# A change to a kernel

A Trainium2 kernel in raw Bass. Each change is traced through the code before it is run; then its result is given, and at the end why.

## The inputs

From the reference program:

~~~python
D_MODEL = 1024
BATCH = 1
SEQ = 256
DEPTH = 2
DEC_BATCH = 1
DEC_SEQ = 64
PAST_LEN = 128
CHUNK = 64
H_A = 4
DK_A = 128
DV_A = 128
CONV_W = 4
H_B = 4
DH_B = 64
BAND_CHUNKS = 8
REL_CLIP = 128
H_C = 4
DK_C = 64
DV_C = 64
ROPE_BASE = 10000.0
D_FF = 2816
EPS = 1e-6
NEG_INF = -1e30
MIX_A = H_A * DV_A
MIX_B = H_B * DH_B
MIX_C = H_C * DV_C
MIX = MIX_A + MIX_B + MIX_C
CONV_DIM = 2 * H_A * DK_A + H_A * DV_A
BAND = BAND_CHUNKS * CHUNK
IN_SIZES = (CONV_DIM, MIX_A, H_A, H_A, MIX_B, MIX_B, MIX_B, H_C * DK_C, H_C * DK_C, MIX_C, MIX_C)
IN_COLS = sum(IN_SIZES)
kernel_name = "hybrid_streaming_encoder_step"
_drawn_inputs = setup_inputs
def setup_inputs(seed: int = 0) -> dict:
    key = jax.random.key(seed)
    ks = jax.random.split(key, 32)
    f32 = jnp.float32
    nrm = lambda k, shape, scale: jax.random.normal(k, shape, f32) * scale
    band_len = min(BAND, PAST_LEN)
    dt = jnp.exp(jax.random.uniform(ks[20], (DEPTH, H_A), f32, math.log(1e-3), math.log(1e-1)))
    return {
        "x_prompt": nrm(ks[0], (BATCH, SEQ, D_MODEL), 1.0),
        "x_sample": nrm(ks[1], (DEC_BATCH, DEC_SEQ, D_MODEL), 1.0),
        "state_gdn": nrm(ks[2], (DEPTH, DEC_BATCH, H_A, DK_A, DV_A), DK_A ** -0.5),
        "state_conv": nrm(ks[3], (DEPTH, DEC_BATCH, CONV_W - 1, CONV_DIM), 1.0),
        "cache_band_k": nrm(ks[4], (DEPTH, DEC_BATCH, band_len, H_B, DH_B), 1.0),
        "cache_band_v": nrm(ks[5], (DEPTH, DEC_BATCH, band_len, H_B, DH_B), 1.0),
        "state_ret": nrm(ks[6], (DEPTH, DEC_BATCH, H_C, DK_C, DV_C), 0.5),
        "norm_ffn1": 1.0 + nrm(ks[7], (DEPTH, D_MODEL), 0.02),
        "w_ffn1_gate": nrm(ks[8], (DEPTH, D_MODEL, D_FF), D_MODEL ** -0.5),
        "w_ffn1_up": nrm(ks[9], (DEPTH, D_MODEL, D_FF), D_MODEL ** -0.5),
        "w_ffn1_down": nrm(ks[10], (DEPTH, D_FF, D_MODEL), D_FF ** -0.5),
        "norm_mix": 1.0 + nrm(ks[11], (DEPTH, D_MODEL), 0.02),
        "w_in": nrm(ks[12], (DEPTH, D_MODEL, IN_COLS), D_MODEL ** -0.5),
        "conv_w": nrm(ks[13], (DEPTH, CONV_W, CONV_DIM), CONV_W ** -0.5),
        "a_log": jnp.log(jax.random.uniform(ks[14], (DEPTH, H_A), f32, 1.0, 16.0)),
        "dt_bias": dt + jnp.log(-jnp.expm1(-dt)),
        "gdn_norm": 1.0 + nrm(ks[15], (DEPTH, DV_A), 0.02),
        "rel_bias": nrm(ks[16], (DEPTH, H_B, 2 * REL_CLIP + 1), 0.1),
        "w_out": nrm(ks[17], (DEPTH, MIX, D_MODEL), MIX ** -0.5),
        "norm_ffn2": 1.0 + nrm(ks[18], (DEPTH, D_MODEL), 0.02),
        "w_ffn2_gate": nrm(ks[19], (DEPTH, D_MODEL, D_FF), D_MODEL ** -0.5),
        "w_ffn2_up": nrm(ks[21], (DEPTH, D_MODEL, D_FF), D_MODEL ** -0.5),
        "w_ffn2_down": nrm(ks[22], (DEPTH, D_FF, D_MODEL), D_FF ** -0.5),
        "norm_final": 1.0 + nrm(ks[23], (D_MODEL,), 0.02),
    }
def setup_inputs(seed=0):
    import zlib
    import numpy as np
    out = dict(_drawn_inputs(seed))
    spreads = {}
    factors = {'norm_ffn1': 3.756,
     'gdn_norm': 22.617,
     'rel_bias': 23.104,
     'norm_ffn2': 5.332,
     'norm_final': 8.48,
     'cache_band_k': 3.996,
     'cache_band_v': 3.036}
    for name, (base, spread) in spreads.items():
        noise = np.random.default_rng([zlib.crc32(name.encode()), seed]).standard_normal(out[name].shape)
        drawn = base * np.exp(spread * noise) if base else spread * noise
        out[name] = jnp.asarray(drawn.astype(out[name].dtype))
    for name, factor in factors.items():
        out[name] = (out[name] * factor).astype(out[name].dtype)
    return out
~~~

## The kernel

This version passes the check below. Parts that the changes do not touch are left out, as marked.

~~~python
from contextlib import ExitStack
import math
import numpy as np
import concourse.bass as bass
from concourse import mybir
F32 = mybir.dt.float32
F32R = mybir.dt.float32r
ACT = mybir.ActivationFunctionType
ALU = mybir.AluOpType
AX_X = mybir.AxisListType.X
P = 128
DEPTH, D_MODEL, D_FF = 2, 1024, 2816
SEQ, DEC = 256, 64
T = SEQ + DEC
PAST = 128
EPS = 1e-6
NEG = -1e30
KD = D_MODEL // P
KF = D_FF // P
NJ = KF // 2
H = 4
CONV_W, CONV_DIM = 4, 1536
CB = CONV_DIM // P
IN_COLS = 3848
TAIL0 = 2048
REL = 257
PAD = CONV_W - 1
UPW = PAD + SEQ + PAD + DEC
CW = UPW - PAD
TILES = [(0, 0, 128), (128, 128, 128), (256, 256 + PAD, 64)]
LN_EXP = "natural_log_exp_and_others"
RAW, SPLIT = 3, 2
SLOT = 2048
DOWN_K = KF // 2
U_FFN = 2 * NJ + 2 * KD
U_FFN1, U_IN, U_OUT, U_FFN2 = 0, U_FFN, U_FFN + 16, U_FFN + 20
UNITS = 2 * U_FFN + 20
assert UNITS % RAW == 0
R_F1, R_MIX, R_F2, R_CONV, R_GDN, R_STATE, R_FINAL = 0, 8, 16, 24, 72, 73, 109
NPAR = 117
G_ROW = {"f1": R_F1, "mix": R_MIX, "f2": R_F2, "fin": R_FINAL}
BUFFERS = ("vb", "kt", "aT", "Vt", "U", "Us", "Vn", "Ysb", "lm")
PAR_LOADS = 7
FIRST_CONSTS = 2 * P + 2
IN_UNITS = [("conv", 2, 512), ("tail", 0, TAIL0), ("conv", 3, 768), ("conv", 0, 0), ("conv", 1, 256),
            ("conv", 4, 1024), ("conv", 5, 1280), ("qb", 0, 2056), ("kb", 0, 2312), ("vb", 0, 2568),
            ("qc", 0, 2824), ("kc", 0, 3080), ("vc", 0, 3336), ("gc", 0, 3592), ("z", 0, 1536),
            ("z", 1, 1792)]
UNIT_OF = {unit[:2]: n for n, unit in enumerate(IN_UNITS)}
TAIL = UNIT_OF["tail", 0]
CONV_SEQ = [i for kind, i, _ in IN_UNITS if kind == "conv"]
CONV_POS = {i: at for at, i in enumerate(CONV_SEQ)}
PARTS = 4
HB, QB = 64, 32
LEVELS = {t: [s for s in (2, 4, 8, 16, 32, 64) if s < L] for t, (_, _, L) in enumerate(TILES)}
def work(text):
    return [tuple(int(x) if x.isdigit() else x for x in word.split(":")) for word in text.split()]
PE_WORK = work("""
# ... lines 59 to 72 left out
ACT_WORK = work("""
# ... lines 74 to 82 left out
DVE_WORK = work("""
# ... lines 84 to 94 left out
POOL_WORK = work("""
# ... lines 96 to 98 left out
def ranks(*orders):
    out = {}
    for order in orders:
        seen = {}
        for step in order:
            seen[step[0]] = seen.get(step[0], 0) + 1
            out[step] = seen[step[0]]
    return out
RANK = ranks(PE_WORK, ACT_WORK, DVE_WORK, POOL_WORK)
SPLIT_ORDER = (4, 5, 6, 7, 0, 1, 2, 3)
LO_SLOT = {4: 6, 5: 7, 6: 0, 7: 1, 0: 2, 1: 3, 2: 4, 3: 5}
PER_TILE = ("vt", "D", "G", "QK", "kt", "T1", "Y", "Z", "kS", "vn", "o", "Su", "on", "btok", "ctok", "cqk", "oC", "R",
            "eD", "lm", "t1", "y", "as", "ktv", "vtv", "vnv", "osq", "Suv", "rno", "btv", "oCv", "ug",
            "lmx", "U", "W", "z", "aT", "qs", "kSv", "og", "zg", "ctv", "cqv", "qd", "Rv")
def small_uses():
    yield ("stat", 0)
    for s in PE_WORK:
        if s == ("stat",):
            yield ("stat", 1)
        elif s[0] not in ("part", "proj"):
            yield s
    yield ("stat", 2)
STORES = 10
USE = {key: (i % 4, i // 4) for i, key in enumerate(small_uses())}
Y_BANKS = (0, 1, 4, 5, 6, 7)
BANK_USES = [sum(k == n for k, _ in USE.values()) for n in range(4)]
def unit_cols(u):
    if u == U_IN + TAIL:
        return KD * P
    return DOWN_K * P if any(u0 + 2 * NJ <= u < u0 + U_FFN for u0 in (U_FFN1, U_FFN2)) else SLOT
PER_LAYER = dict(hh_f1=8, hl_f1=8, sq_f1=8, sum_f1=7, hh_mix=8, hl_mix=8, sq_mix=8, sum_mix=7, hh_f2=8, hl_f2=8, sq_f2=4,
                 sum_f2=4, o_hi_done=8, o_lo_done=8, rstd_done=3, gate_normed=22, gate_silu=22, gate_scaled=22,
                 product=22, act_hi_done=22, act_lo_done=22, x_ffn1=8, x_out=4, x_ffn2=8, hi_half=16, lo_half=16,
                 unit_out=16, pads_zero=1, state_kept=6, tap0_done=6, conv_done=12, last_kept=6, silu_done=6, sq2_done=4,
# ... lines 133 to 170 left out
    for L in (128, 64):
        parts[f"gk{L}"] = (np.exp(lg[None, :] * (L - 1.0 - i[:, None])) * 0.125).astype(f)
        parts[f"gl{L}"] = np.stack([np.exp(lg[2 * b + i // 64] * L) for b in range(2)], 1).astype(f)
    at, n = {}, 0
    for k, v in parts.items():
        at[k] = (n, v.shape[1])
        n += v.shape[1]
    return np.concatenate(list(parts.values()), 1), at
def build(nc, x_prompt, x_sample, state_gdn, state_conv, cache_k, cache_v, state_ret, norm_ffn1, w_g1, w_u1, w_d1,
          norm_mix, w_in, conv_w, a_log, dt_bias, gdn_norm, rel_bias, w_out, norm_ffn2, w_g2, w_u2, w_d2,
          norm_final, consts, y_prompt, y_sample, p_gdn, p_conv, p_k, p_v, p_ret, s_gdn, s_conv, s_k, s_v, s_ret):
    _, CAT = constants()
    ctx = ExitStack()
    with ctx:
        def sb(name, shape, dt=F32):
            return ctx.enter_context(nc.sbuf_tensor(name, shape, dt))
        def sem(name):
            return ctx.enter_context(nc.semaphore(name))
        bias_row = nc.dram_tensor("bias_row", (H, 384), F32, kind="Internal")
        bias_copies = nc.dram_tensor("bias_copies", (P, H, 384), F32, kind="Internal")
        cst = sb("cst", [P, consts.shape[1]])
        xT = sb("xT", [P, KD, T])
        with ExitStack() as late:
            yg = late.enter_context(nc.sbuf_tensor("yg", [P, KD, T], F32))
        hh = sb("hh", [P, KD, T], F32R)
        hl = sb("hl", [P, KD, T], F32R)
        raw = sb("raw", [P, RAW, SLOT])
        whi = sb("whi", [P, SPLIT, SLOT], F32R)
        wlo = sb("wlo", [P, SPLIT, SLOT], F32R)
        tmp = sb("tmp", [P, 8, CW])
        rstd = sb("rstd", [P, T])
        par_all = sb("par_all", [P, DEPTH, NPAR])
        bias = sb("bias", [P, H, 256])
# ... lines 204 to 209 left out
        spare = sb("spare", [P, 6])
        rs = sb("rs", [P, 3])
        with ExitStack() as ffn:
            act_hi = ffn.enter_context(nc.sbuf_tensor("act_hi", [P, KF, T], F32R))
            act_lo = ffn.enter_context(nc.sbuf_tensor("act_lo", [P, KF, T], F32R))
            gs = ffn.enter_context(nc.sbuf_tensor("gs", [P, 2, T], F32))
            prod = ffn.enter_context(nc.sbuf_tensor("prod", [P, 2, T], F32))
        with ExitStack() as ends:
            tok = ends.enter_context(nc.sbuf_tensor("tok", [P, 3, D_MODEL], F32))
            parrow = ends.enter_context(nc.sbuf_tensor("parrow", [NPAR, DEPTH, P], F32))
        with ExitStack() as shared:
            up = shared.enter_context(nc.sbuf_tensor("up", [P, 4, UPW], F32))
        with ExitStack() as shared:
            z = shared.enter_context(nc.sbuf_tensor("z", [P, 4, T], F32))
        sb("up_rest", [P, 4 * UPW])
        with ExitStack() as mixed:
            mixed.enter_context(nc.sbuf_tensor("q_rows", [P, 4 * CW + 8], F32))
            o_hi = mixed.enter_context(nc.sbuf_tensor("o_hi", [P, KD, T], F32R))
        qkv = sb("qkv", [P, CB, CW])
        with ExitStack() as mixed:
            o_lo = mixed.enter_context(nc.sbuf_tensor("o_lo", [P, KD, T], F32R))
# ... lines 231 to 239 left out
        GX, AX, RX, G, NDR, ND, ED = 0, 2, 4, 6, 7, 8, 9
        rn = sb("rn", [P, 2, CW])
        edl = sb("edl", [P, 3, H])
        def square(buf, at=0, n=P):
            return buf.rearrange("p h l -> p (h l)")[:, at:at + H * n].rearrange("p (h l) -> p h l", h=H)
        B = []
# ... lines 246 to 256 left out
        def both(Vn, L):
            v = square(Vn, 0, DEC).rearrange("p h l -> p (h l)").rearrange("p (a h l) -> p a h l", a=2, h=H)
            return v[0:L, 0], v[0:L, 1]
        def joined(Vn):
            return square(Vn, H * DEC, DEC)[0:HB]
        def quarters(L):
            return [slice(QB * c, QB * c + QB) for c in range(L // QB)]
# ... lines 264 to 279 left out
        psum = ctx.enter_context(nc.psum_tensor("psum", [P, 8, 512], F32))
        def C(name, rows=P, cols=None):
            at, n = CAT[name]
            return cst[0:rows, at:at + (cols or n)]
        landed = [sem(f"landed{i}") for i in range(RAW)]
        hi_done = sem("hi_done")
        lo_done = sem("lo_done")
        unit_used = sem("unit_used")
        par_loaded = sem("par_loaded")
        par_turned = sem("par_turned")
        gate_loaded = sem("gate_loaded")
        state_loaded = sem("state_loaded")
        cache_loaded = sem("cache_loaded")
        row_loaded = sem("row_loaded")
# ... lines 294 to 297 left out
        marks = {n: sem(n) for n in PER_LAYER}
        def marks_of(layer):
            def S(name, n):
                return marks[name], layer * PER_LAYER[name] + n
            return S
        STEP = {n: sem(n) for n in ("act_step", "dve_step", "pool_step")}
        filled = [sem(f"filled{i}") for i in range(4)]
        drained = [sem(f"drained{i}") for i in range(4)]
        END = {n: sem(n) for n in ("hh_fin", "sq_fin", "sum_fin", "y_turned", "token_stat", "rs_done", "y_act", "y_dve",
                                   "y_stored")}
        ident_loaded = sem("ident_loaded")
        consts_loaded = sem("consts_loaded")
        x_loaded = sem("x_loaded")
        x_turned = sem("x_turned")
        x_in = sem("x_in")
        def small(key):
            return psum[:, 4 + USE[key][0], :]
        def banks_of(layer):
            def use(key):
                k, n = USE[key]
                return k, layer * BANK_USES[k] + n
            def open_bank(pe, key):
                k, n = use(key)
                if n:
                    pe.wait_ge(drained[k], n)
            def fill(ins, key):
                ins.then_inc(filled[USE[key][0]], 1)
            def wait_filled(eng, key):
                k, n = use(key)
                eng.wait_ge(filled[k], n + 1)
            def wait_drained(eng, key):
                k, n = use(key)
                eng.wait_ge(drained[k], n + 1)
            return open_bank, fill, wait_filled, wait_drained
        class Engine:
            def __init__(self, eng, step):
                self.eng, self.step, self.done = eng, STEP[step], 0
                self.layer, self.counts = 0, {}
            def next_layer(self):
                assert all(n == (self.layer + 1) * PER_LAYER[name] for name, n in self.counts.items()), self.counts
                self.layer += 1
                return self
            def do(self, ins, name=None):
                if name is None:
                    self.done += 1
                    ins.then_inc(self.step, 1)
                    self.eng.wait_ge(self.step, self.done)
                    return
                self.counts[name] = self.counts.get(name, 0) + 1
                ins.then_inc(marks[name], 1)
                self.eng.wait_ge(marks[name], self.counts[name])
            def drain(self, ins, key):
                k, n = USE[key]
                ins.then_inc(drained[k], 1)
                self.eng.wait_ge(drained[k], self.layer * BANK_USES[k] + n + 1)
        def in_turn(eng, first, blocks, last, body):
            for n in range(first):
                body(n, 0)
            assert (blocks - first - last) % 2 == 0
            if blocks - first - last:
                with eng.Fori(0, (blocks - first - last) // 2) as i:
                    body(first, i)
                    body(first + 1, i)
            for n in range(blocks - last, blocks):
                body(n, 0)
        def pairs_of(L):
            return [(slice(HB * a, HB * a + QB), slice(HB * a + QB, HB * a + HB)) for a in range(L // HB)]
        def convs_done(i):
            return max(RANK["conv", i, c] for c in range(2))
        def column(layer, at):
            return par_all[:, layer, at:at + 1]
        def rows_of(n):
            return rstd[:, None, :].to_broadcast([P, n, T])
        block = ctx.enter_context(nc.Block())
        @block.sync
        def _(sp):
            def load(layer, u, src):
                sp.wait_ge(lo_done, layer * UNITS + u + 1)
                n = src.shape[1] * src.shape[2]
                dst = raw[:, u % RAW, 0:n].rearrange("p (k c) -> p k c", k=src.shape[1])
                sp.dma_start(dst, src).then_inc(landed[u % RAW], 16)
            def view(w, layer, row0, rows, col, cols):
                return w[layer, row0:row0 + rows, col:col + cols].rearrange("(k p) c -> p k c", p=P)
            def ffn_units(layer, u0, wg, wu, wd):
                for j in range(NJ):
                    load(layer, u0 + 2 * j, view(wg, layer, 0, D_MODEL, j * 256, 256))
                    load(layer, u0 + 2 * j + 1, view(wu, layer, 0, D_MODEL, j * 256, 256))
                for b in range(KD):
                    for r in range(2):
                        load(layer, u0 + 2 * NJ + 2 * b + r, view(wd, layer, r * DOWN_K * P, DOWN_K * P, b * P, P))
            for t in range(2):
                sp.dma_start(tok[:, t, :], x_prompt[0, t * P:(t + 1) * P, :]).then_inc(x_loaded, 16)
            sp.dma_start(tok[0:DEC, 2, :], x_sample[0]).then_inc(x_loaded, 16)
            for layer in range(DEPTH):
                ffn_units(layer, U_FFN1, w_g1, w_u1, w_d1)
                for n, (kind, _, col) in enumerate(IN_UNITS):
                    load(layer, U_IN + n, view(w_in, layer, 0, D_MODEL, col, P if kind == "tail" else 256))
                for d in range(4):
                    load(layer, U_OUT + d, view(w_out, layer, 0, D_MODEL, d * 256, 256))
                ffn_units(layer, U_FFN2, w_g2, w_u2, w_d2)
            for t, (_, _, L) in enumerate(TILES):
                r0 = 64 if t == 2 else 0
                for half, done in ((0, "y_act"), (1, "y_dve")):
                    sp.wait_ge(END[done], t + 1)
                    cols = slice(half * 512, half * 512 + 512)
                    dst = y_sample[0, :, cols] if t == 2 else y_prompt[0, t * P:(t + 1) * P, cols]
                    sp.dma_start(dst, tok[r0:r0 + L, t, cols]).then_inc(END["y_stored"], 16)
            sp.wait_ge(END["y_stored"], 6 * 16)
        @block.gpsimd
        def _(pool):
            pool.memset(spare[:, 3:4], 0.0).then_inc(lo_done, RAW)
            pool.wait_ge(lo_done, RAW)
            pool.memset(spare[:, 4:5], 0.0).then_inc(unit_used, SPLIT)
            pool.wait_ge(unit_used, SPLIT)
            def idle(n):
                return pool.tensor_tensor(spare[:, n:n + 1], C("eps"), C("eps"), ALU.add)
            def add_squares(me, S, src, dst, last):
                for k in range(1, last + 1):
                    pool.wait_ge(*S(src, k + 1))
                    me.do(pool.tensor_tensor(tmp[:, 0, 0:T], tmp[:, 0, 0:T], tmp[:, k, 0:T], ALU.add), dst)
            for layer in range(DEPTH):
                S = marks_of(layer)
                open_bank, fill, wait_filled, wait_drained = banks_of(layer)
                me = Engine(pool, "pool_step") if layer == 0 else me.next_layer()
                one = slice(layer, layer + 1)
                add_squares(me, S, "sq_f1", "sum_f1", KD - 1)
                if layer:
                    pool.wait_ge(*marks_of(layer - 1)("x_out", 1))
                pool.wait_ge(*S("gate_silu", 1))
                if layer == 0:
                    pool.dma_start(cst[:, FIRST_CONSTS:], consts[:, FIRST_CONSTS:]).then_inc(consts_loaded, 16)
# ... lines 429 to 443 left out
                me.do(pool.tensor_scalar(row[:, 0:P], C("ones", H), row[:, P:P + 1], None, ALU.mult))
# ... lines 445 to 458 left out
                def store(dst, src):
                    nonlocal stores
                    pool.dma_start(dst, src).then_inc(stored, 16)
                    stores += 16
                for step in POOL_WORK:
# ... lines 464 to 478 left out
                    elif kind == "ug":
                        L = TILES[t][2]
# ... lines 481 to 520 left out
                for d in (1, 2, 3):
                    pool.wait_ge(*S("sq_f2", d + 1))
                    me.do(pool.tensor_tensor(tmp[:, 0:2, 0:T], tmp[:, 0:2, 0:T], tmp[:, 2 * d:2 * d + 2, 0:T], ALU.add),
                          "sum_f2")
# ... lines 525 to 527 left out
            for k in range(1, KD - 1):
                pool.wait_ge(END["sq_fin"], k + 1)
                pool.tensor_tensor(tmp[:, 0, 0:T], tmp[:, 0, 0:T], tmp[:, k, 0:T], ALU.add).then_inc(END["sum_fin"], 1)
                pool.wait_ge(END["sum_fin"], k)
        @block.tensor
        def _(pe):
            def products(layer, u, i, nk, nb, hi, lo, banks, k0=0, start=True, stop=True, before=None, slot=None):
                pe.wait_ge(lo_done, layer * UNITS + 4 * i + u + 1 + RAW)
                s, width = u % SPLIT, nb * P
                for k in range(nk):
                    if before:
                        before(k)
                    for b in range(nb):
                        out = psum[:, banks[b], 0:T]
                        at = k * width + b * P
                        wh, wl = whi[:, s, at:at + P], wlo[:, s, at:at + P]
                        pe.matmul(out, wh, hi[:, k0 + k, :], start=start and k == 0, stop=False)
                        pe.matmul(out, wh, lo[:, slot[k] if slot else k0 + k, :], start=False, stop=False)
                        mm = pe.matmul(out, wl, hi[:, k0 + k, :], start=False, stop=stop and k == nk - 1)
                mm.then_inc(unit_used, 1)
            def statistics(i, summed, n):
                key = ("stat", i)
                open_bank(pe, key)
                pe.wait_ge(*S(summed, n))
                fill(pe.matmul(small(key)[:, 0:T], C("ones"), tmp[:, 0, 0:T], start=True, stop=True), key)
            def ffn_products(layer, u0, f, ready, stat):
                x_done = "x_ffn2" if f else "x_ffn1"
                last = f == 1 and layer == DEPTH - 1
                def gate_up(n, i):
                    u = u0 + 2 * n
                    if n:
                        pe.wait_ge(*S("gate_normed", NJ * f + 2 * i + n))
                    products(layer, u, i, KD, 2, hh, hl, (2 * f, 2 * f + 1), before=None if n else ready)
                    if n == 0:
                        statistics(*stat)
                        if f:
                            pe.wait_ge(*S("x_out", 4))
                    else:
                        pe.wait_ge(*S("product", NJ * f + 2 * i + n))
                    products(layer, u + 1, i, KD, 2, hh, hl, (2 - 2 * f, 3 - 2 * f))
                def act_ready(k0):
                    return lambda k: pe.wait_ge(*S("act_lo_done", NJ * f + (k0 + k) // 2 + 1))
                def down(n, i):
                    u = u0 + 2 * NJ + 2 * n
                    if n == 0:
                        pe.wait_ge(*S("gate_normed", NJ * f + NJ))
                    if n >= 2:
                        pe.wait_ge(*S(x_done, 2 * i + n - 1))
                    products(layer, u, i, DOWN_K, 1, act_hi, act_lo, (2 * f + n % 2,), stop=False,
                             before=None if n else act_ready(0))
                    products(layer, u + 1, i, DOWN_K, 1, act_hi, act_lo, (2 * f + n % 2,), k0=DOWN_K, start=False,
                             before=None if n else act_ready(DOWN_K))
                    if last and n:
                        turn_out(n - 1)
                in_turn(pe, 1, NJ, 0, gate_up)
                in_turn(pe, KD if last else 2, KD, 0 if last else 2, down)
            def turn_out(k):
                pe.wait_ge(END["hh_fin"], k + 1)
                for t, c0 in enumerate((0, P, T - P)):
                    mm = turn(psum[:, Y_BANKS[2 * t + k // 4], (k % 4) * P:(k % 4 + 1) * P], yg[:, k, c0:c0 + P])
                mm.then_inc(END["y_turned"], 1)
            keys_normed = max(RANK["nk", h] for h in range(H, 2 * H))
            def heads(key, L, width, lhs, rhs):
                bank = small(key)
                for h in range(H):
                    mm = pe.matmul(bank[0:L, h * width:(h + 1) * width], lhs(h), rhs(h), start=True, stop=True)
                fill(mm, key)
            def turn(out, src):
                n = src.shape[0]
                return pe.transpose(out, src, C("ident", n, n))
            pe.wait_ge(ident_loaded, 16)
            pe.wait_ge(par_loaded, PAR_LOADS * 16)
            for n in range(DEPTH):
                turn(psum[:, 6 + n, 0:NPAR], parrow[:, n, :]).then_inc(par_turned, 1)
            pe.wait_ge(x_loaded, 48)
            for k in range(KD):
                if k == 6:
                    pe.wait_ge(par_turned, DEPTH + 1)
                for t, (c0, _, L) in enumerate(TILES):
                    mm = turn(psum[:, k, c0:c0 + L], tok[0:L, t, k * P:(k + 1) * P])
                mm.then_inc(x_turned, 1)
            for layer in range(DEPTH):
                S = marks_of(layer)
                open_bank, fill, wait_filled, wait_drained = banks_of(layer)
                if layer == 0:
                    pe.wait_ge(x_in, 2)
                ffn_products(layer, U_FFN1, 0, lambda k: pe.wait_ge(*S("hl_f1", k + 1)), (0, "sum_f1", KD - 1))
                pe.wait_ge(consts_loaded, 16)
                for step in PE_WORK:
                    kind, t = step[0], (step[1] if len(step) > 1 else None)
                    if kind == "part":
# ... lines 619 to 624 left out
                        if t and (part == parts // 2 or t == TAIL):
                            pe.wait_ge(lo_done, layer * UNITS + U_IN + t + 1 + RAW)
                        elif t and part == 0:
                            pe.wait_ge(*S("lo_half", t - (t >= TAIL)))
                        for k in range(part * ks, part * ks + ks):
                            if t == 0:
                                pe.wait_ge(*S("hl_mix", k + 1))
                                if k == 0:
                                    pe.wait_ge(lo_done, layer * UNITS + U_IN + 1 + RAW)
                            for b in range(nb):
                                out = psum[:, 2 - 2 * (t % 2) + b, 0:T]
# ... lines 636 to 640 left out
                        if part == parts - 1:
                            mm.then_inc(unit_used, 1)
                        continue
                    if kind == "proj":
                        at = step[2]
                        if at == 0:
                            pe.wait_ge(lo_done, layer * UNITS + U_OUT + t + 1 + RAW)
                            pe.wait_ge(*S("unit_out", RANK["out", 14 + t]))
                        pe.wait_ge(*S("o_lo_done", at + 1))
# ... lines 650 to 906 left out
        def _(act):
            A = act.activation
            def split_hi(layer, u):
                if u == UNITS:
                    layer, u = layer + 1, 0
                if layer == DEPTH:
                    return
                n = unit_cols(u)
                act.wait_ge(landed[u % RAW], (layer * (UNITS // RAW) + u // RAW + 1) * 16)
                act.wait_ge(unit_used, layer * UNITS + u + 1)
                ins = A(whi[:, u % SPLIT, 0:n], raw[:, u % RAW, 0:n], ACT.Copy)
                ins.then_inc(hi_done, 1)
                act.wait_ge(hi_done, layer * UNITS + u + 1)
            def split_hi_half(layer, u, c, me):
                act.wait_ge(landed[u % RAW], (layer * (UNITS // RAW) + u // RAW + 1) * 16)
                act.wait_ge(unit_used, layer * UNITS + u + 1)
                cols = slice(c * SLOT // 2, (c + 1) * SLOT // 2)
                ins = A(whi[:, u % SPLIT, cols], raw[:, u % RAW, cols], ACT.Copy)
                if c == 0 and u != U_IN + TAIL:
                    me.do(ins, "hi_half")
                else:
                    ins.then_inc(hi_done, 1)
                    act.wait_ge(hi_done, layer * UNITS + u + 1)
            def rsqrt(dst, src, scale, me, key, name, extra=0.0):
                me.drain(A(dst, src, ACT.Ln, bias=C("eps"), scale=scale), key)
                me.do(A(dst, dst, ACT.Exp, bias=extra, scale=-0.5), name)
            def scaled_hi(layer, norm, k, dst, ins_done):
                ins_done(A(dst[:, k, :], xT[:, k, :], ACT.Copy, scale=column(layer, G_ROW[norm] + k)))
            def squares(k, n, ins_done):
                ins_done(A(tmp[:, k:k + n, 0:T], xT[:, k:k + n, :], ACT.Square))
            def marked(me, name):
                return lambda ins: me.do(ins, name)
            def ended(name, value):
                def ins_done(ins):
                    ins.then_inc(END[name], 1)
                    act.wait_ge(END[name], value)
                return ins_done
            def statistics(i, me):
                key = ("stat", i)
                wait_filled(act, key)
                rsqrt(rstd[:, :], small(key)[:, 0:T], 1.0 / D_MODEL, me, key, "rstd_done")
            def ffn(layer, u0, f, stat, norm, me):
                def act_hi_of(n):
                    act.wait_ge(*S("product", NJ * f + n + 1))
                    me.do(A(act_hi[:, 2 * n:2 * n + 2, :], prod[:, :, :], ACT.Copy), "act_hi_done")
                def next_input(n):
                    act.wait_ge(*S("x_ffn2" if f else "x_ffn1", n + 1))
                    if norm == "fin":
                        scaled_hi(layer, norm, n, yg, ended("hh_fin", n + 1))
                        squares(n, 1, ended("sq_fin", n + 1))
                    else:
                        scaled_hi(layer + (norm == "f1"), norm, n, hh, marked(me, "hh_" + norm))
                        squares(n, 1, marked(me, "sq_" + norm))
                for n in range(NJ):
                    split_hi(layer, u0 + 2 * n + 1)
                    if n:
                        act_hi_of(n - 1)
                    else:
                        statistics(stat, me)
                    split_hi(layer, u0 + 2 * n + 2)
                    act.wait_ge(*S("gate_normed", NJ * f + n + 1))
# ... lines 968 to 976 left out
                    split_hi(layer, u + 2)
                next_input(KD - 1)
            act.dma_start(cst[:, 0:FIRST_CONSTS], consts[:, 0:FIRST_CONSTS]).then_inc(ident_loaded, 16)
            for w, at, n in ((norm_ffn1, R_F1, 8), (norm_mix, R_MIX, 8), (norm_ffn2, R_F2, 8), (gdn_norm, R_GDN, 1)):
                act.dma_start(parrow[at:at + n, :, :], w.rearrange("a (b p) -> b a p", p=P)).then_inc(par_loaded, 16)
            act.dma_start(parrow[R_CONV:R_CONV + 4 * CB, :, :], conv_w.rearrange("a j (b p) -> (j b) a p", p=P)
                          ).then_inc(par_loaded, 16)
            act.dma_start(parrow[R_STATE:R_STATE + PAD * CB, :, :],
                          state_conv.rearrange("a e j (b p) -> (e j b) a p", p=P)).then_inc(par_loaded, 16)
            act.dma_start(parrow[R_FINAL:R_FINAL + 8, :, :],
                          norm_final.rearrange("(b p) -> b p", p=P)[:, None, :].to_broadcast([8, DEPTH, P])
                          ).then_inc(par_loaded, 16)
            act.wait_ge(par_turned, DEPTH + 1)
            me = Engine(act, "act_step")
            for k in range(KD):
                act.wait_ge(x_in, k + 1)
                scaled_hi(0, "f1", k, hh, marked(me, "hh_f1"))
                squares(k, 1, marked(me, "sq_f1"))
                if k == 3:
                    split_hi(0, 0)
            act.preload_act_table_set(LN_EXP)
            for layer in range(DEPTH):
                S = marks_of(layer)
                open_bank, fill, wait_filled, wait_drained = banks_of(layer)
# ... lines 1001 to 1202 left out
                def next_rows(d):
                    act.wait_ge(*S("x_out", d + 1))
                    for k in (2 * d, 2 * d + 1):
                        scaled_hi(layer, "f2", k, hh, marked(me, "hh_f2"))
                    squares(2 * d, 2, marked(me, "sq_f2"))
# ... lines 1208 to 1226 left out
        def _(dve):
            V = dve
            def split_lo(layer, u):
                if u == UNITS:
                    layer, u = layer + 1, 0
                if layer == DEPTH:
                    return
                n, s = unit_cols(u), u % SPLIT
                dve.wait_ge(hi_done, layer * UNITS + u + 1)
                V.tensor_tensor(wlo[:, s, 0:n], raw[:, u % RAW, 0:n], whi[:, s, 0:n].bitcast(F32),
                                ALU.subtract).then_inc(lo_done, 1)
                dve.wait_ge(lo_done, layer * UNITS + u + 1 + RAW)
            def split_lo_half(layer, u, c, me):
                cols = slice(c * SLOT // 2, (c + 1) * SLOT // 2)
                s = u % SPLIT
                half = c == 0 and u != U_IN + TAIL
                if half:
                    dve.wait_ge(*marks_of(layer)("hi_half", u - U_IN - (u >= U_IN + TAIL)))
                else:
                    dve.wait_ge(hi_done, layer * UNITS + u + 1)
                ins = V.tensor_tensor(wlo[:, s, cols], raw[:, u % RAW, cols], whi[:, s, cols].bitcast(F32), ALU.subtract)
                if half:
                    me.do(ins, "lo_half")
                else:
                    ins.then_inc(lo_done, 1)
                    dve.wait_ge(lo_done, layer * UNITS + u + 1 + RAW)
            def wait_products(layer, u):
                dve.wait_ge(unit_used, layer * UNITS + u + 1 + SPLIT)
            def scaled_lo(layer, norm, k, me):
                dve.wait_ge(*marks_of(layer)("hh_" + norm, k + 1))
                me.do(V.scalar_tensor_tensor(hl[:, k, :], xT[:, k, :], column(layer, G_ROW[norm] + k),
                                             hh[:, k, :].bitcast(F32), ALU.mult, ALU.subtract), "hl_" + norm)
            def ffn(layer, u0, f, norm, me):
                def product_of(n):
                    wait_products(layer, u0 + 2 * n + 1)
                    me.do(V.tensor_tensor(prod[:, :, :], gs[:, :, :], psum[:, 2 - 2 * f:4 - 2 * f, 0:T], ALU.mult), "product")
                def act_lo_of(n):
                    dve.wait_ge(*S("act_hi_done", NJ * f + n + 1))
                    me.do(V.tensor_tensor(act_lo[:, 2 * n:2 * n + 2, :], prod[:, :, :],
                                          act_hi[:, 2 * n:2 * n + 2, :].bitcast(F32), ALU.subtract), "act_lo_done")
                def update(n):
                    wait_products(layer, u0 + 2 * NJ + 2 * n + 1)
                    me.do(V.scalar_tensor_tensor(xT[:, n, :], psum[:, 2 * f + n % 2, 0:T], 0.5, xT[:, n, :], ALU.mult, ALU.add),
                          "x_ffn2" if f else "x_ffn1")
                def next_lo(n):
                    if norm != "fin":
                        scaled_lo(layer + (norm == "f1"), norm, n, me)
                for n in range(NJ):
# ... lines 1275 to 1278 left out
                    if n:
                        act_lo_of(n - 1)
                    else:
                        dve.wait_ge(*S("rstd_done", 1 + 2 * f))
                    wait_products(layer, u)
                    me.do(V.tensor_tensor(gs[:, :, :], psum[:, 2 * f:2 * f + 2, 0:T], rows_of(2), ALU.mult), "gate_normed")
                    split_lo(layer, u + 2)
# ... lines 1286 to 1298 left out
                update(KD - 1)
                next_lo(KD - 1)
            me = Engine(dve, "dve_step")
            dve.wait_ge(par_turned, DEPTH)
            V.tensor_copy(par_all[:, :, :], psum[:, 6:6 + DEPTH, 0:NPAR]).then_inc(par_turned, 1)
            dve.wait_ge(par_turned, DEPTH + 1)
            for k in range(KD):
                dve.wait_ge(x_turned, k + 1)
                V.tensor_copy(xT[:, k, :], psum[:, k, 0:T]).then_inc(x_in, 1)
                dve.wait_ge(x_in, k + 1)
                if k:
                    scaled_lo(0, "f1", k - 1, me)
                if k == 4:
                    split_lo(0, 0)
            scaled_lo(0, "f1", KD - 1, me)
            for layer in range(DEPTH):
                S = marks_of(layer)
                open_bank, fill, wait_filled, wait_drained = banks_of(layer)
# ... lines 1317 to 1325 left out
                for step in DVE_WORK:
# ... lines 1327 to 1336 left out
                    elif kind == "out":
                        wait_products(layer, U_IN + t)
                        if t == 0:
                            dve.wait_ge(*S("rstd_done", 2))
                        what, i, _ = IN_UNITS[t]
                        src = psum[:, 2 - 2 * (t % 2):4 - 2 * (t % 2), 0:T]
# ... lines 1343 to 1567 left out
                def residual(d):
                    wait_products(layer, U_OUT + d)
                    x = xT[:, 2 * d:2 * d + 2, :]
                    me.do(V.tensor_tensor(x, psum[:, 2 - 2 * (d % 2):4 - 2 * (d % 2), 0:T], x, ALU.add), "x_out")
                def next_rows(d):
                    for k in (2 * d, 2 * d + 1):
                        scaled_lo(layer, "f2", k, me)
# ... lines 1575 to 1591 left out
_INS = ["x_prompt", "x_sample", "state_gdn", "state_conv", "cache_band_k", "cache_band_v", "state_ret", "norm_ffn1",
        "w_ffn1_gate", "w_ffn1_up", "w_ffn1_down", "norm_mix", "w_in", "conv_w", "a_log", "dt_bias", "gdn_norm",
        "rel_bias", "w_out", "norm_ffn2", "w_ffn2_gate", "w_ffn2_up", "w_ffn2_down", "norm_final"]
_OUTS = [(1, SEQ, D_MODEL), (1, DEC, D_MODEL),
# ... lines 1596 to 1599 left out
def kernel(**inputs):
# ... lines 1601 to 1607 left out
    for name, a in arrays.items():
        args.append(nc.dram_tensor(name, a.shape, mybir.dt.from_np(a.dtype), kind="ExternalInput").ap())
    for i, shape in enumerate(_OUTS):
        args.append(nc.dram_tensor(f"out_{i}", shape, F32, kind="ExternalOutput").ap())
# ... lines 1612 to 1615 left out
~~~

## The check

Each version is built for the chip and then run in the instruction-level simulator with its race detector on. The run must end, and the outputs must be finite and agree with the reference within bounds. A version can fail by a data race, a semaphore race, a deadlock, NaN or inf, wrong values, a read of memory that it has not written, or a refusal by the build. The simulator fills memory that was never written with NaN and refuses most reads of bytes that still belong to an earlier tile.

## Change 1, to the kernel above

~~~diff
--- before.py
+++ after.py
@@ -40,7 +40,7 @@
 NPAR = 117
 G_ROW = {"f1": R_F1, "mix": R_MIX, "f2": R_F2, "fin": R_FINAL}
 BUFFERS = ("vb", "kt", "aT", "Vt", "U", "Us", "Vn", "Ysb", "lm")
-PAR_LOADS = 7
+PAR_LOADS = 6
 FIRST_CONSTS = 2 * P + 2
 IN_UNITS = [("conv", 2, 512), ("tail", 0, TAIL0), ("conv", 3, 768), ("conv", 0, 0), ("conv", 1, 256),
             ("conv", 4, 1024), ("conv", 5, 1280), ("qb", 0, 2056), ("kb", 0, 2312), ("vb", 0, 2568),
@@ -126,7 +126,7 @@
     if u == U_IN + TAIL:
         return KD * P
     return DOWN_K * P if any(u0 + 2 * NJ <= u < u0 + U_FFN for u0 in (U_FFN1, U_FFN2)) else SLOT
-PER_LAYER = dict(hh_f1=8, hl_f1=8, sq_f1=8, sum_f1=7, hh_mix=8, hl_mix=8, sq_mix=8, sum_mix=7, hh_f2=8, hl_f2=8, sq_f2=4,
+PER_LAYER = dict(hh_f1=8, hl_f1=8, sq_f1=0, sum_f1=0, hh_mix=8, hl_mix=8, sq_mix=8, sum_mix=7, hh_f2=8, hl_f2=8, sq_f2=4,
                  sum_f2=4, o_hi_done=8, o_lo_done=8, rstd_done=3, gate_normed=22, gate_silu=22, gate_scaled=22,
                  product=22, act_hi_done=22, act_lo_done=22, x_ffn1=8, x_out=4, x_ffn2=8, hi_half=16, lo_half=16,
                  unit_out=16, pads_zero=1, state_kept=6, tap0_done=6, conv_done=12, last_kept=6, silu_done=6, sq2_done=4,
@@ -287,6 +287,10 @@
         unit_used = sem("unit_used")
         par_loaded = sem("par_loaded")
         par_turned = sem("par_turned")
+        first_hi = sem("first_hi")
+        first_lo = sem("first_lo")
+        token_rs = sem("token_rs")
+        spread_rs = sem("spread_rs")
         gate_loaded = sem("gate_loaded")
         state_loaded = sem("state_loaded")
         cache_loaded = sem("cache_loaded")
@@ -409,19 +413,26 @@
             pool.wait_ge(lo_done, RAW)
             pool.memset(spare[:, 4:5], 0.0).then_inc(unit_used, SPLIT)
             pool.wait_ge(unit_used, SPLIT)
+            pool.memset(rs[:, :], 1.0).then_inc(token_rs, 1)
+            pool.wait_ge(token_rs, 1)
             def idle(n):
                 return pool.tensor_tensor(spare[:, n:n + 1], C("eps"), C("eps"), ALU.add)
             def add_squares(me, S, src, dst, last):
                 for k in range(1, last + 1):
                     pool.wait_ge(*S(src, k + 1))
                     me.do(pool.tensor_tensor(tmp[:, 0, 0:T], tmp[:, 0, 0:T], tmp[:, k, 0:T], ALU.add), dst)
+            pool.wait_ge(ident_loaded, 16)
+            pool.wait_ge(token_rs, 6)
+            for t, (_, _, L) in enumerate(TILES):
+                pool.tensor_scalar(tmp[0:L, t, 0:L], C("ident", L, L), rs[0:L, t:t + 1], None, ALU.mult).then_inc(spread_rs, 1)
+                pool.wait_ge(spread_rs, t + 1)
             for layer in range(DEPTH):
                 S = marks_of(layer)
                 open_bank, fill, wait_filled, wait_drained = banks_of(layer)
                 me = Engine(pool, "pool_step") if layer == 0 else me.next_layer()
                 one = slice(layer, layer + 1)
-                add_squares(me, S, "sq_f1", "sum_f1", KD - 1)
                 if layer:
+                    add_squares(me, S, "sq_f1", "sum_f1", KD - 1)
                     pool.wait_ge(*marks_of(layer - 1)("x_out", 1))
                 pool.wait_ge(*S("gate_silu", 1))
                 if layer == 0:
@@ -532,7 +543,8 @@
         @block.tensor
         def _(pe):
             def products(layer, u, i, nk, nb, hi, lo, banks, k0=0, start=True, stop=True, before=None, slot=None):
-                pe.wait_ge(lo_done, layer * UNITS + 4 * i + u + 1 + RAW)
+                if layer or u:
+                    pe.wait_ge(lo_done, layer * UNITS + 4 * i + u + 1 + RAW)
                 s, width = u % SPLIT, nb * P
                 for k in range(nk):
                     if before:
@@ -545,6 +557,17 @@
                         pe.matmul(out, wh, lo[:, slot[k] if slot else k0 + k, :], start=False, stop=False)
                         mm = pe.matmul(out, wl, hi[:, k0 + k, :], start=False, stop=stop and k == nk - 1)
                 mm.then_inc(unit_used, 1)
+            def token_statistics():
+                pe.wait_ge(par_loaded, PAR_LOADS * 16)
+                pe.wait_ge(x_in, KD)
+                for m in range(DEPTH):
+                    mm = turn(psum[:, 6 + m, 0:NPAR], parrow[:, m, :])
+                mm.then_inc(par_turned, 1)
+                key = ("stat", 0)
+                for t, (c0, _, L) in enumerate(TILES):
+                    pe.wait_ge(spread_rs, t + 1)
+                    mm = pe.matmul(small(key)[:, c0:c0 + L], C("ones", L), tmp[0:L, t, 0:L], start=True, stop=True)
+                fill(mm, key)
             def statistics(i, summed, n):
                 key = ("stat", i)
                 open_bank(pe, key)
@@ -558,13 +581,16 @@
                     if n:
                         pe.wait_ge(*S("gate_normed", NJ * f + 2 * i + n))
                     products(layer, u, i, KD, 2, hh, hl, (2 * f, 2 * f + 1), before=None if n else ready)
+                    opening = layer == 0 and f == 0 and n == 0
                     if n == 0:
-                        statistics(*stat)
+                        if not opening:
+                            statistics(*stat)
                         if f:
                             pe.wait_ge(*S("x_out", 4))
                     else:
                         pe.wait_ge(*S("product", NJ * f + 2 * i + n))
-                    products(layer, u + 1, i, KD, 2, hh, hl, (2 - 2 * f, 3 - 2 * f))
+                    products(layer, u + 1, i, KD, 2, hh, hl, (2 - 2 * f, 3 - 2 * f),
+                             before=(lambda k: token_statistics() if k == 3 else None) if opening else None)
                 def act_ready(k0):
                     return lambda k: pe.wait_ge(*S("act_lo_done", NJ * f + (k0 + k) // 2 + 1))
                 def down(n, i):
@@ -596,13 +622,11 @@
                 n = src.shape[0]
                 return pe.transpose(out, src, C("ident", n, n))
             pe.wait_ge(ident_loaded, 16)
-            pe.wait_ge(par_loaded, PAR_LOADS * 16)
-            for n in range(DEPTH):
-                turn(psum[:, 6 + n, 0:NPAR], parrow[:, n, :]).then_inc(par_turned, 1)
-            pe.wait_ge(x_loaded, 48)
+            pe.wait_ge(x_loaded, 64)
+            turn(psum[:, 7, 0:KD], parrow[R_F1:R_F1 + KD, 0, :]).then_inc(par_turned, 1)
             for k in range(KD):
-                if k == 6:
-                    pe.wait_ge(par_turned, DEPTH + 1)
+                if k == 7:
+                    pe.wait_ge(par_turned, 2)
                 for t, (c0, _, L) in enumerate(TILES):
                     mm = turn(psum[:, k, c0:c0 + L], tok[0:L, t, k * P:(k + 1) * P])
                 mm.then_inc(x_turned, 1)
@@ -611,7 +635,11 @@
                 open_bank, fill, wait_filled, wait_drained = banks_of(layer)
                 if layer == 0:
                     pe.wait_ge(x_in, 2)
-                ffn_products(layer, U_FFN1, 0, lambda k: pe.wait_ge(*S("hl_f1", k + 1)), (0, "sum_f1", KD - 1))
+                def first_ready(k):
+                    pe.wait_ge(*S("hl_f1", k + 1))
+                    if layer == 0:
+                        pe.wait_ge(*((first_lo, k + 1) if k < KD - 1 else (lo_done, 1 + RAW)))
+                ffn_products(layer, U_FFN1, 0, first_ready, (0, "sum_f1", KD - 1))
                 pe.wait_ge(consts_loaded, 16)
                 for step in PE_WORK:
                     kind, t = step[0], (step[1] if len(step) > 1 else None)
@@ -961,6 +989,11 @@
                     split_hi(layer, u0 + 2 * n + 1)
                     if n:
                         act_hi_of(n - 1)
+                    elif layer == 0 and f == 0:
+                        key = ("stat", 0)
+                        wait_filled(act, key)
+                        me.do(A(rstd[:, :], small(key)[:, 0:T], ACT.Copy), "rstd_done")
+                        me.drain(A(spare[:, 2:3], small(key)[:, 0:1], ACT.Copy), key)
                     else:
                         statistics(stat, me)
                     split_hi(layer, u0 + 2 * n + 2)
@@ -977,8 +1010,9 @@
                     split_hi(layer, u + 2)
                 next_input(KD - 1)
             act.dma_start(cst[:, 0:FIRST_CONSTS], consts[:, 0:FIRST_CONSTS]).then_inc(ident_loaded, 16)
-            for w, at, n in ((norm_ffn1, R_F1, 8), (norm_mix, R_MIX, 8), (norm_ffn2, R_F2, 8), (gdn_norm, R_GDN, 1)):
-                act.dma_start(parrow[at:at + n, :, :], w.rearrange("a (b p) -> b a p", p=P)).then_inc(par_loaded, 16)
+            for w, at, n, loaded in ((norm_ffn1, R_F1, 8, x_loaded), (norm_mix, R_MIX, 8, par_loaded),
+                                     (norm_ffn2, R_F2, 8, par_loaded), (gdn_norm, R_GDN, 1, par_loaded)):
+                act.dma_start(parrow[at:at + n, :, :], w.rearrange("a (b p) -> b a p", p=P)).then_inc(loaded, 16)
             act.dma_start(parrow[R_CONV:R_CONV + 4 * CB, :, :], conv_w.rearrange("a j (b p) -> (j b) a p", p=P)
                           ).then_inc(par_loaded, 16)
             act.dma_start(parrow[R_STATE:R_STATE + PAD * CB, :, :],
@@ -986,15 +1020,33 @@
             act.dma_start(parrow[R_FINAL:R_FINAL + 8, :, :],
                           norm_final.rearrange("(b p) -> b p", p=P)[:, None, :].to_broadcast([8, DEPTH, P])
                           ).then_inc(par_loaded, 16)
-            act.wait_ge(par_turned, DEPTH + 1)
+            act.preload_act_table_set(LN_EXP)
             me = Engine(act, "act_step")
+            act.wait_ge(ident_loaded, 16)
+            act.wait_ge(x_loaded, 64)
+            act.wait_ge(unit_used, SPLIT)
+            act.wait_ge(token_rs, 1)
+            quarters_of = lambda x: x.rearrange("p (a b) -> p a b", a=4)
+            def token_squares(t, L):
+                A(tmp[0:L, 4:8, 0:256], quarters_of(tok[0:L, t, :]), ACT.Square, accum_out=rs[0:L, t:t + 1]
+                  ).then_inc(token_rs, 1)
+                act.wait_ge(token_rs, t + 2)
+            token_squares(0, P)
+            act.wait_ge(par_turned, 2)
             for k in range(KD):
-                act.wait_ge(x_in, k + 1)
-                scaled_hi(0, "f1", k, hh, marked(me, "hh_f1"))
-                squares(k, 1, marked(me, "sq_f1"))
-                if k == 3:
-                    split_hi(0, 0)
-            act.preload_act_table_set(LN_EXP)
+                act.wait_ge(x_turned, k + 1)
+                me.do(A(hh[:, k, :], psum[:, k, 0:T], ACT.Copy, scale=column(0, G_ROW["f1"] + k)), "hh_f1")
+                if k == 0:
+                    act.wait_ge(landed[0], 16)
+                done, count = (first_hi, k + 1) if k < KD - 1 else (hi_done, 1)
+                A(whi[:, 0, k * 256:k * 256 + 256], raw[:, 0, k * 256:k * 256 + 256], ACT.Copy).then_inc(done, 1)
+                act.wait_ge(done, count)
+                if k in (2, 5):
+                    token_squares(k // 2, TILES[k // 2][2])
+            A(rs[:, :], rs[:, :], ACT.Ln, bias=C("eps"), scale=1.0 / D_MODEL).then_inc(token_rs, 1)
+            act.wait_ge(token_rs, 5)
+            A(rs[:, :], rs[:, :], ACT.Exp, scale=-0.5).then_inc(token_rs, 1)
+            act.wait_ge(token_rs, 6)
             for layer in range(DEPTH):
                 S = marks_of(layer)
                 open_bank, fill, wait_filled, wait_drained = banks_of(layer)
@@ -1279,6 +1331,9 @@
                     if n:
                         act_lo_of(n - 1)
                     else:
+                        if layer == 0 and f == 0:
+                            dve.wait_ge(par_turned, 3)
+                            me.do(V.tensor_copy(par_all[:, :, :], psum[:, 6:6 + DEPTH, 0:NPAR]))
                         dve.wait_ge(*S("rstd_done", 1 + 2 * f))
                     wait_products(layer, u)
                     me.do(V.tensor_tensor(gs[:, :, :], psum[:, 2 * f:2 * f + 2, 0:T], rows_of(2), ALU.mult), "gate_normed")
@@ -1299,18 +1354,26 @@
                 update(KD - 1)
                 next_lo(KD - 1)
             me = Engine(dve, "dve_step")
-            dve.wait_ge(par_turned, DEPTH)
-            V.tensor_copy(par_all[:, :, :], psum[:, 6:6 + DEPTH, 0:NPAR]).then_inc(par_turned, 1)
-            dve.wait_ge(par_turned, DEPTH + 1)
-            for k in range(KD):
+            def first_lo_part(k):
+                done, value = (first_hi, k + 1) if k < KD - 1 else (hi_done, 1)
+                dve.wait_ge(done, value)
+                part = slice(k * 256, k * 256 + 256)
+                done, value = (first_lo, k + 1) if k < KD - 1 else (lo_done, 1 + RAW)
+                V.tensor_tensor(wlo[:, 0, part], raw[:, 0, part], whi[:, 0, part].bitcast(F32), ALU.subtract).then_inc(done, 1)
+                dve.wait_ge(done, value)
+            def copy_x(k):
                 dve.wait_ge(x_turned, k + 1)
                 V.tensor_copy(xT[:, k, :], psum[:, k, 0:T]).then_inc(x_in, 1)
                 dve.wait_ge(x_in, k + 1)
-                if k:
-                    scaled_lo(0, "f1", k - 1, me)
-                if k == 4:
-                    split_lo(0, 0)
-            scaled_lo(0, "f1", KD - 1, me)
+            dve.wait_ge(par_turned, 1)
+            V.tensor_copy(par_all[:, 0, 0:KD], psum[:, 7, 0:KD]).then_inc(par_turned, 1)
+            dve.wait_ge(par_turned, 2)
+            for k in range(KD):
+                dve.wait_ge(*marks_of(0)("hh_f1", k + 1))
+                me.do(V.scalar_tensor_tensor(hl[:, k, :], psum[:, k, 0:T], column(0, G_ROW["f1"] + k),
+                                             hh[:, k, :].bitcast(F32), ALU.mult, ALU.subtract), "hl_f1")
+                copy_x(k)
+                first_lo_part(k)
             for layer in range(DEPTH):
                 S = marks_of(layer)
                 open_bank, fill, wait_filled, wait_drained = banks_of(layer)
~~~

### Trace

1. Hunks in order.
 - `PAR_LOADS` goes from 7 to 6. `sq_f1` and `sum_f1` become 0 per layer.
 - Four semaphores are added: `first_hi`, `first_lo`, `token_rs`, `spread_rs`.
 - Pool: memset of `rs`, then three diagonals into `tmp[:,0..2]`. The layer 0 `add_squares` goes.
 - PE: `products` skips its wait at layer 0, u=0. `token_statistics` (banks 6, 7, 4) runs inside unit 1. The opening turn becomes one transpose into bank 7, and `x_loaded` is awaited to 64.
 - PE: `first_ready` adds `first_lo`/`lo_done` waits.
 - ACT: a Copy of the statistic into `rstd`, norm_ffn1 counted on `x_loaded`, token squares, `hh` from PSUM, unit 0 split in eight parts.
 - DVE: a late full `par_all` copy, `hl` from PSUM, eight low parts.

2. DMA counts. `x_loaded` receives three token loads and norm_ffn1, 4*16 = 64. `par_loaded` receives norm_mix, norm_ffn2, gdn_norm, conv, state and final, 6*16 = 96 = `PAR_LOADS * 16`. Every wait asks for the full total, so no DMA in flight can fill another's count, the hazard that the Trainium skill's DMA page describes when transfers share a semaphore.

3. Does zero per layer break `next_layer`'s assertion? On Pool, layer 0 no longer makes `sum_f1`, so the name is absent from `counts`. On ACT, the layer step is in unprinted lines; the passing kernel has `hh_f1` at 8 before layer 0 and 16 after layer 0's `next_input`, so the assertion with 8 would not hold there, and `next_layer` is not what steps it. The zero for `sq_f1` therefore meets no assertion there. In layer 1, `S("sq_f1", k+1)` is 0+k+1, met by the 8 marks at the end of layer 0; `S("sum_f1", 7)` is 7, met by Pool's seven adds. Counts agree.

4. `par_turned`. PE increments to 1 after the turn into `psum[:, 7, 0:KD]`. DVE waits 1, copies, makes 2. ACT waits 2, and PE waits 2 at k=7 before overwriting bank 7. The third increment comes from `token_statistics` after `pe.wait_ge(x_in, KD)`, hence after DVE's. Each value has one possible source.

5. Opening loop, k=0. ACT waits `x_turned` 1 and writes `hh[:,0]` from bank 0; DVE waits `hh_f1` 1, then reads bank 0 twice. ACT and DVE never meet in one bank, since DVE's read follows ACT's completed one. k=3: ACT in bank 3, DVE there only after mark 4, PE in a later bank. k=7: bank 7 was freed by `par_turned` 2. The `scalar_tensor_tensor` has one PSUM tensor (`psum[:, k]`), one SBUF tensor and a pointer scalar, within the limit of one PSUM tensor input the Trainium skill's PSUM page gives.

6. Unit 0 split. Part k covers columns k*256 to k*256+256, matching `at = k * width + b * P` with width 256. ACT marks `first_hi` 1..7, then `hi_done` 1; DVE marks `first_lo` 1..7, then `lo_done` 4. PE for k<7 waits `first_lo` k+1, and at k=7 waits `1 + RAW` = 4, so the skipped wait in `products` is replaced part by part. Could DVE's `lo_done` increment precede Pool's `RAW`? ACT waits `unit_used >= SPLIT`, which Pool makes after its own `lo_done` wait, so the order holds. SP reloads slot 0 for u=3 at `lo_done` 4, after every reader.

7. PE banks after the turns. Unit 0 writes banks 0, 1 after `x_in` 2, which follows the last DVE reads there. Unit 1 writes 2, 3 after `lo_done` 5; DVE has passed `copy_x(7)` by then. `token_statistics` takes `("stat", 0)` = bank 4 and banks 6, 7 after `x_in` 8. The open accumulations in banks 2, 3 are untouched, as first-matmul clearing is per bank.

8. Token statistics data. `token_rs`: Pool 1, squares 2, 3 (k=2, t=1), 4 (k=5, t=2), Ln 5, Exp 6. Tile 2 fills rows 0..63 only; rows 64..127 of column 2 hold Pool's 1.0, so Ln reads no unwritten byte. Squares write `tmp[:,4:8,0:256]`, within CW=323; Pool writes `tmp[:,0..2]`, so no overlap. The diagonals are `tmp[0:L, t, 0:L]`, and ones of `[L,128]` times the diagonal spreads each token's value over 128 partitions at columns 0, 128, 256. All 320 columns of bank 4 are written. The three starts in one bank clear only bits, and the groups use disjoint columns. `rs` is (sum/1024 + eps)^-0.5, what `rsqrt` formed.

9. Is there a cycle? PE at unit 1, k=3 needs Pool, which needs `token_rs` 6, from ACT before its layer loop. PE enters unit 1 with `lo_done` 5, needing ACT's `split_hi(..., 1)`, printed before the wait on `("stat", 0)`. DVE's `split_lo` of unit 1 falls in partly left out `ffn` lines; the printed tail splits only u+2, after `gate_normed`, so unit 1 belongs before the branch that waits `par_turned` 3. Nothing closes a cycle.

10. Late `parrow` reads. `parrow` and `tok` share space with `act_hi` and the mixer buffers. `act_hi_of(0)` waits `product` 1, after all of unit 1. Pool's mixer loads wait `gate_silu` 1, which follows `gate_normed`, `rstd_done` and the bank 4 fill issued after the turns; matmuls complete in program order per the Trainium skill's TensorE page. ACT's reads of `tok` end before `token_rs` 4.

11. Late `par_all` copy. It rewrites columns 0..7 with the same values after all `hh_f1` marks, so ACT is no longer reading. Other columns first matter at the mix norm, after `x_ffn1`, or on Pool after `gate_silu`; both follow this `me.do`. Banks 6, 7 are next filled in the mixer, after `gate_normed`.

12. Statistic readout. ACT copies bank 4 into `rstd`, marks `rstd_done` 1, then drains with a one-column Copy into `spare[:, 2:3]`. `drained[0]` becomes 1 as before. No other user of `spare` column 2 is in the printed lines; Pool's memsets use 3 and 4. The total of semaphores cannot be formed from printed lines either; it grows by four.

13. Weighing. The riskiest new access is PE's read of `wlo[:, 0]` without the unit wait; `pe.wait_ge(*((first_lo, k + 1) if k < KD - 1 else (lo_done, 1 + RAW)))` closes it. The late `parrow` turns close through `product` and `gate_silu`. No fault was found in the printed lines, so a pass is forecast, with the residue in `spare` and the semaphore total.

Verdict before the run: it passes the check (chance of passing: 85 in 100).

### Result

The version passed the check.

## Why change 1 passed

A near version failed with a data race:

~~~text
PsumBankConflict: PSUM bank conflict (core 0): DVE READ(psum) and the earlier Activation READ(psum) both use PSUM bank 1, partitions 0-31, and nothing orders them: the earlier instruction is Activation instruction #12 and engine DVE is only synchronized with Activation instructions through #10.
Prior Instruction I-8578 : ACT Activation wait:S[x_turned]>=2 out=[dt.float32r@hh_set+320:[[2560, 128], [1, 320]]] in=[dt.float32@psum_set+512:[[4096, 128], [1, 320]], 0, dt.float32@par_all_set+1:[[234, 128], [1, 1]], 0] func=ActivationFunctionType.Copy  update:S[hh_f1]++1
[cut]
~~~

From that version to this one:

~~~diff
--- before.py
+++ after.py
@@ -1373,10 +1373,6 @@
                 me.do(V.scalar_tensor_tensor(hl[:, k, :], psum[:, k, 0:T], column(0, G_ROW["f1"] + k),
                                              hh[:, k, :].bitcast(F32), ALU.mult, ALU.subtract), "hl_f1")
-                if k == 0:
-                    copy_x(0)
-                    copy_x(1)
+                copy_x(k)
                 first_lo_part(k)
-                if 0 < k < KD - 1:
-                    copy_x(k + 1)
             for layer in range(DEPTH):
                 S = marks_of(layer)
~~~

The place most easily broken is the opening loop, where ACT and DVE now read the same PSUM bank. Before the change ACT waited `x_in` and read `xT`; DVE alone read the turned banks. Now ACT's `A(hh[:, k, :], psum[:, k, 0:T], ...)` and DVE's `hl` and `copy_x(k)` all read bank k. The rule, in the message and in the Trainium skill's PSUM page alike, is that two engines must be ordered on a bank and quadrant even when both only read.

Here `dve.wait_ge(*marks_of(0)("hh_f1", k + 1))` comes before both DVE reads of bank k, and `copy_x(k)` stays in the same trip. ACT's read of that bank has therefore completed.

The near version called `copy_x(1)` at k = 0. DVE had then waited only for `hh_f1` 1 and, inside `copy_x`, for `x_turned` 2. That orders PE's turn, but not ACT's read of bank 1, which also starts at `x_turned` 2 and marks `hh_f1` second. The message names that ACT read, instruction #12, and says DVE was synchronized only through #10. The DVE instruction is cut off; it is likely the `V.tensor_copy` of `copy_x(1)`. Its later `copy_x(k + 1)` calls had the same gap (not run past the first report).

The trace in hindsight. The forecast was right. Step 5 decided it: it orders DVE's two reads of bank k behind ACT's completed one; the near version lacked that order for the `copy_x` reads of banks 1 to 7. Step 13 named the `wlo` parts as the riskiest access; the near run points to step 5's bank instead. Steps 3, 9 and 12 leaned on left-out lines: how ACT steps its layer, where DVE splits unit 1, whether `spare` column 2 has other users, and the semaphore total. The pass settles these for the simulator: no assertion, cycle, race or refusal appeared. Step 10's sharing of space by `tok` and `parrow` rests on partly printed allocations. A chip run is not run.

To carry over. When an engine's input moves from an SBUF copy to the PSUM bank itself, check for each bank that the other engine's read waits on that engine's mark for the same bank, not merely on the producer's; reads against reads count.
